# A change to a kernel

A Trainium2 kernel in raw Bass. Each change is traced through the code before it is run; then its result is given, and at the end why.

## The inputs

From the reference program:

~~~python
D_MODEL = 1024
BATCH = 1
SEQ = 512
DEPTH = 1
CHUNK = 64
EPS = 1e-6
D_CONV = D_MODEL
CONV_K = 31
SSM_EXPAND = 2
D_INNER = SSM_EXPAND * D_MODEL
SSM_HEADDIM = 64
SSM_HEADS = D_INNER // SSM_HEADDIM
SSM_GROUPS = 4
SSM_HPG = SSM_HEADS // SSM_GROUPS
SSM_STATE = 128
SSM_CONV_K = 4
N_BRANCHES = 2
IN_GLU = 2 * D_CONV
IN_Z = D_INNER
IN_XBC = D_INNER + 2 * SSM_GROUPS * SSM_STATE
IN_DT = SSM_HEADS
IN_GATE = N_BRANCHES * D_MODEL
D_IN_PROJ = IN_GLU + IN_Z + IN_XBC + IN_DT + IN_GATE
MOE_GROUPS = 8
MOE_EXPERTS_PER_GROUP = 8
N_EXPERTS = MOE_GROUPS * MOE_EXPERTS_PER_GROUP
MOE_TOP_K = 2
D_FF_EXPERT = D_MODEL // 2
MOE_BLOCK = 128
DEPTH_2 = 2
HEAD_DIM = 64
SB_HEADS = 8
SB_WIDTH = SB_HEADS * HEAD_DIM
NSA_HEADS = 8
NSA_KV_HEADS = 2
NSA_GROUP = NSA_HEADS // NSA_KV_HEADS
NSA_WIDTH = NSA_HEADS * HEAD_DIM
NSA_KV_WIDTH = NSA_KV_HEADS * HEAD_DIM
NSA_BRANCHES = 3
CMP_LEN = 32
CMP_STRIDE = 16
CMP_HIDDEN = 256
SEL_BLOCK = 64
SEL_TOP_N = 8
WINDOW = 512
def setup_inputs(seed=0):
    out = dict(first_inputs(seed))
    for name, value in second_inputs(seed + 1).items():
        if name != "x":
            out[name + "_2"] = value
    return out
def setup_inputs(seed=0):
    import zlib
    import numpy as np
    out = dict(_drawn_inputs(seed))
    spreads = {}
    factors = {'b_ada': 2.82,
     'norm1_g': 8.0,
     'cv_dw_b': 8.0,
     'cv_ln_g': 8.0,
     'cv_ln_b': 8.0,
     'ssm_conv_b': 8.0,
     'd_skip': 16.03,
     'ssm_norm_g': 8.0,
     'norm2_g': 6.066,
     'b_grp': 8.0,
     'b_er': 8.0,
     'norm_g_2': 5.763,
     'q_norm_g_2': 8.0,
     'k_norm_g_2': 8.0,
     'cmp_pe_2': 3.986,
     'cmp_b1_2': 8.0}
    for name, (base, spread) in spreads.items():
        noise = np.random.default_rng([zlib.crc32(name.encode()), seed]).standard_normal(out[name].shape)
        drawn = base * np.exp(spread * noise) if base else spread * noise
        out[name] = jnp.asarray(drawn.astype(out[name].dtype))
    for name, factor in factors.items():
        out[name] = (out[name] * factor).astype(out[name].dtype)
    return out
~~~

## The kernel

This version passes the check below. Parts that the changes do not touch are left out, as marked.

~~~python
import itertools
import math
from contextlib import ExitStack
import concourse.bass as bass
from concourse import mybir
F32 = mybir.dt.float32
I32 = mybir.dt.int32
U32 = mybir.dt.uint32
ALU = mybir.AluOpType
ACT = mybir.ActivationFunctionType
AX_X = mybir.AxisListType.X
P = 128
# ... lines 13 to 15 left out
KD = D // P
EPS = 1e-6
CONV_K, SSM_K = 31, 4
D_INNER, HEADS, HD, GROUPS, STATE = 2048, 32, 64, 4, 128
# ... lines 20 to 38 left out
CREDIT = 1
# ... lines 40 to 56 left out
class Chain:
    def __init__(self, eng, sem):
        self.eng, self.sem, self.n, self.base = eng, sem, 0, 0
    def link(self, ins):
        ins.then_inc(self.sem, 1)
        self.n += 1
        self.eng.wait_ge(self.sem, self.base + self.n)
def build(nc, a, out):
    ctx = ExitStack()
    with ctx:
        sems = {}
        def S(name):
            if name not in sems:
                sems[name] = ctx.enter_context(nc.semaphore(name))
            return sems[name]
        def sb(name, cols, dt=F32):
            return ctx.enter_context(nc.sbuf_tensor(name, [P, cols], dt))
        PS = ctx.enter_context(nc.psum_tensor("PS", [P, 8, 512], F32))
# ... lines 75 to 81 left out
        TAIL = sb("TAIL", 10752)
# ... lines 83 to 110 left out
        XP = v3(TAIL[:, 4096:4096 + 3 * 516], 516)
# ... lines 112 to 119 left out
        UB = v3(S1[:, 0:4352], 544)
# ... lines 121 to 139 left out
        N_VEC = len(vec_rows)
# ... lines 141 to 149 left out
        ADA0 = 4
        ADA_AFTER = {7: (4, 5), 11: (6, 7), 15: (8, 9), 19: (10,), 23: (11,)}
        ADA_AT, XBC_AT = {}, {}
        slabs = []
# ... lines 154 to 163 left out
        Z0 = len(slabs)
        slabs += [(cols(w_in, W_Z + 512 * i), "chunk_product", AFTER["z_product"] + 4 * i + 4) for i in range(4)]
        GL0 = len(slabs)
# ... lines 167 to 170 left out
        for cb in range(2):
            slabs.append((cols(w_in, W_GATE + D + 512 * cb), "gate_product", 4 * cb + 4))
            for kh in range(2):
                slabs.append((cols(a["w_ssm_out"][0], 512 * cb, r0=1024 * kh), "ssm_product", 8 * cb + 4 * kh + 4))
        CO0 = len(slabs)
        for half, w_ in enumerate((w_in[:, W_GATE:W_GATE + D], a["w_cv_out"][0])):
            slabs += [(cols(w_, 512 * cb), "chunk_product", AFTER["cvout_product"] + KD * half + 4 * cb + 4) for cb in range(2)]
        MX0 = len(slabs)
        for cb in range(2):
            slabs.append((cols(a["w_mix_out"][0], 512 * cb), "chunk_product", AFTER["mix_product"] + 4 * cb + 4))
        sorted_d = nc.dram_tensor("sorted_rows", [NASG, D], F32).ap()
        y_d = nc.dram_tensor("expert_rows", [NASG + WIN, D], F32).ap()
        BR = sb("BR", 72)
        N2R = v3(S0[:, 0:4096], D)
# ... lines 185 to 232 left out
        def sp_moe(sp):
            def load(b, j, e):
                w = [a["w1"], a["w3"], a["w2"]][j][0]
                src = w[bass.ds(e, 1)].rearrange("o (p k) n -> (o p) (k n)", p=P)
                sem = S(f"slab{(NSLAB1 + j) % NSLOT}_landed") if b == 0 else S(f"odd{j}_landed")
                sp.dma_start(expert_slot(b, j), src).then_inc(sem, 16)
            for j in range(3):
                _, sem, value = slabs[NSLAB1 - NSLOT + j]
                sp.wait_ge(S(sem), value)
                load(0, j, 0)
            sp.wait_ge(S("scattered"), 16 * 8)
            sp.wait_ge(S("vector_milestone"), AFTER["tab_ready"] + 1)
            sp.wait_ge(S("vector_milestone"), AFTER["route_done"] + 1)
            load(1, 0, 1)
            load(1, 1, 1)
            sp.wait_ge(S("transposed"), AFTER["sorted_turned"] + 16)
            load(1, 2, 1)
            with sp.Fori(1, NEXP // 2) as m:
                for b in range(2):
                    e = 2 * m + b
                    end = table(sp, ROW_END, e - 2, 1, MAXW)
                    for j, sem in enumerate(("h1_mm", "h3_mm", "y_part")):
                        sp.wait_ge(S(sem), CREDIT + end)
                        load(b, j, e)
            sp_second(sp)
        def pool_moe(pool):
            pool.wait_ge(S("mix2_ready"), KD)
            pool.wait_ge(S("ssm_product"), 16)
            pool_masks(pool)
            pool.iota(IOI, [[1, NEXP]], base=0, channel_multiplier=0).then_inc(S("iota_ready"), 1)
            pool.wait_ge(S("vector_milestone"), AFTER["pos_ready"] + 1)
            pool.wait_ge(S("n2_rows"), 8)
            for k in range(TOPK):
                for t in range(NT):
                    pool.indirect_dma_start(
                        out=sorted_d, out_offset=bass.IndirectOffsetOnAxis(ap=POS[:, 4 * k + t:4 * k + t + 1], axis=0),
                        in_=N2R[:, t, :], in_offset=None).then_inc(S("scattered"), 16)
            pool.wait_ge(S("n2_ready"), KD)
            pool.dma_start(y_d[NASG:NROW, :], YO).then_inc(S("y_stored"), 16)
            pool.wait_ge(S("vector_milestone"), AFTER["tab_ready"] + 1)
            with pool.Fori(0, NEXP) as e:
                start = table(pool, ROW_START, e, 0, NASG)
                nwin = table(pool, ROW_NWIN, e, 1, T // WIN)
                before = table(pool, ROW_BEFORE, e, 0, MAXW)
                with pool.Fori(0, nwin) as i:
                    w = before + i
                    pool.wait_ge(S("yo_act"), CREDIT + w + 1)
                    pool.wait_ge(S("yo_dve"), CREDIT + w + 1)
                    pool.wait_ge(S("y_stored"), 16 * w + 16)
                    pool.dma_start(y_d[window(start, i), :], YO).then_inc(S("y_stored"), 16)
            pool.wait_ge(S("vector_milestone"), AFTER["rows_complete"] + 1)
            for n in (0, 4, 1, 5, 2, 6, 3, 7):
                pool.indirect_dma_start(out=YG[:, n, :], out_offset=None, in_=y_d[0:NASG, :],
# ... lines 286 to 295 stand in the diff
                t, half = n // 2, n % 2
# ... lines 297 to 319 left out
            for n in range(16):
                j, half = n // 2, n % 2
# ... lines 322 to 332 left out
            with pe.Fori(0, NEXP // 2) as m_:
                for b in range(2):
# ... lines 335 to 339 left out
                    with pe.Fori(0, nwin) as i:
# ... lines 341 to 358 left out
                        pe.wait_ge(S("yp_dve"), CREDIT + w)
# ... lines 360 to 364 left out
                        pe.wait_ge(S("yo_act"), CREDIT + w)
                        pe.wait_ge(S("yo_dve"), CREDIT + w)
                        pe.wait_ge(S("yp_act"), CREDIT + w + 1)
                        mm(PS[0:WIN, 5, :], fold[:, :], YP[:, 0:512], True, True).then_inc(S("yo_mm"), 1)
                        pe.wait_ge(S("yp_dve"), CREDIT + w + 1)
                        mm(PS[0:WIN, 6, :], fold[:, :], YP[:, 512:D], True, True).then_inc(S("yo_mm"), 1)
            for k in range(KD):
# ... lines 372 to 375 left out
                else:
                    total = table(pe, ROW_END, NEXP - 1, 1, MAXW)
                    pe.wait_ge(S("hp_act"), CREDIT + total)
                    pe.wait_ge(S("hp_dve"), CREDIT + total)
                for t in range(NT):
                    m = pe.transpose(PS[:, k % 2, P * t:P * t + P], YG[:, t, P * k:P * k + P], ident[:, :])
                m.then_inc(S("transposed"), 1)
            stats(4, KD)
            pe_second(pe, mm, stats)
        def act_moe(act, square, root):
            act.wait_ge(S("ssm_product"), 16)
            act.dma_start(WR[:, :, 0:NGRP], cols(a["w_grp"][0], 0, NGRP)).then_inc(S("router_landed"), 16)
# ... lines 388 to 414 left out
            with act.Fori(0, NEXP) as e:
                nwin = table(act, ROW_NWIN, e, 1, T // WIN)
                before = table(act, ROW_BEFORE, e, 0, MAXW)
                with act.Fori(0, nwin) as i:
                    w = before + i
                    act.wait_ge(S("h1_mm"), CREDIT + w + 1)
                    act.wait_ge(S("fold_mm"), CREDIT + w)
                    act.activation(HP[:, 0, :], PS[:, 0, :], ACT.Copy).then_inc(S("hp_act"), 1)
                    act.wait_ge(S("fold_mm"), CREDIT + w + 1)
                    act.activation(HS, v3(PS[:, 2, 0:P], WIN), ACT.Silu).then_inc(S("hs_ready"), 1)
                    act.wait_ge(S("y_part"), CREDIT + w + 1)
                    act.wait_ge(S("yo_mm"), CREDIT + 2 * w)
                    act.activation(YP[:, 0:512], PS[:, 3, :], ACT.Copy).then_inc(S("yp_act"), 1)
                    act.wait_ge(S("yo_mm"), CREDIT + 2 * w + 1)
                    act.wait_ge(S("y_stored"), 16 * w + 16)
                    act.activation(YO[:, 0:512], PS[0:WIN, 5, :], ACT.Copy).then_inc(S("yo_act"), 1)
            for k in range(KD):
                act.wait_ge(S("h2_ready"), k + 1)
                square(xT[:, k, :])
            root(4, D, 1)
            act_second(act, square, root)
        def dve_moe(dve, link, rstd, scaled, norm_done):
            dve.wait_ge(S("iota_ready"), 1)
            dve.wait_ge(S("router_landed"), 32)
            link(dve.tensor_copy(IOF, IOI))
            dve.wait_ge(S("logits"), 1)
            link(dve.tensor_tensor(LG, v3(PS[:, 0, 0:288], 72), BR[:, None, :].to_broadcast([P, NT, 72]), ALU.add))
            for t in range(NT):
                link(dve.max(GV[:, t, :], LG[:, t, 0:NGRP]))
                link(dve.max_index(GI[:, t, :], GV[:, t, :], LG[:, t, 0:NGRP]))
# ... lines 445 to 492 left out
            with dve.Fori(0, NEXP // 2) as m_:
                for b in range(2):
# ... lines 495 to 498 left out
                    with dve.Fori(0, nwin) as i:
# ... lines 500 to 509 left out
                        dve.wait_ge(S("y_part"), CREDIT + w + 1)
                        dve.wait_ge(S("yo_mm"), CREDIT + 2 * w)
                        dve.tensor_copy(YP[:, 512:D], PS[:, 4, :]).then_inc(S("yp_dve"), 1)
                        dve.wait_ge(S("yo_mm"), CREDIT + 2 * w + 2)
# ... lines 514 to 516 left out
            dve.wait_ge(S("y_part"), CREDIT + total)
# ... lines 518 to 528 left out
            rstd()
            dve.wait_ge(S("h2_ready"), KD)
            for k in range(KD):
                scaled(xT[:, k, :], xT[:, k, :], COL[:, C_FIN + k:C_FIN + k + 1], "norm_scaled")
            norm_done("norm_scaled", AFTER["x2_ready"] + KD)
            dve_second(dve, link, rstd, scaled, norm_done)
        SLAB2 = NSLAB1 + 3 * (NEXP // 2)
        SQB, RTB = 48, 8
        SQL, RTL, PJL, MGL = 15, 8, 31, 32
        W_KC, W_KW, W_NZ = 4 * 512 + 512, 4 * 512 + 512 + 512, 3352
# ... lines 539 to 581 left out
        def sp_second(sp):
            def w2in(L, c0, n=512):
                return a["w_in_2"][bass.ds(L, 1), :, c0:c0 + n].rearrange("o (k p) n -> (o p) k n", p=P)
            def square_w(name, L, c0):
                return a[name][bass.ds(L, 1), :, c0:c0 + 512].rearrange("o (k p) n -> (o p) k n", p=P)
            def plan(L):
                out_ = [(w2in(L, 0), 512, "pj", 4), (w2in(L, 4 * 512), 512, "pj", 8), (w2in(L, W_KC), 512, "pj", 12)]
                for y in range(2):
                    out_.append((a["cmp_w1_2"][bass.ds(L, 1), y].rearrange("o (l p) n -> (o p) l n", p=P), 256, "hid", y + 1))
                out_.append((w2in(L, W_KW, 280), 280, "pj", 15))
                out_ += [(w2in(L, 512 * i), 512, "pj", 4 * i + 15) for i in range(1, 4)]
                out_.append((w2in(L, W_NZ), 512, "pj", 31))
                for i, (name, c0) in enumerate((("w_up_a_2", 3864), ("w_up_b_2", 4888))):
                    out_.append((a[name][bass.ds(L, 1)].rearrange("o (k p) n -> (o p) k n", p=P), D, "mg", 16 * i + 8))
                    for cb in range(2):
                        out_.append((w2in(L, c0 + 512 * cb), 512, "mg", 16 * i + 12 + 4 * cb))
                for cb in range(2):
                    out_.append((square_w("w_out_2", L, 512 * cb), 512, "xo", 4 * cb + 4))
                return out_
            per = {"pj": PJL, "hid": 2, "mg": MGL, "xo": KD}
            with sp.Fori(0, LAYERS) as L:
                steps = plan(L)
                for j, (src, n, _, _) in enumerate(steps):
                    if j >= NSLOT:
                        _, _, sem, value = steps[j - NSLOT]
                        sp.wait_ge(S(sem), (CREDIT if sem == "xo" else 0) + per[sem] * L + value)
                    else:
                        sp.wait_ge(S("xo"), CREDIT + KD * L)
                        sp.wait_ge(S("gathered"), 16 * 8)
                    i = SLAB2 + j
                    sp.dma_start(v3(slot2(j)[:, 0:src.shape[1] * n], n), src).then_inc(S(f"slab{i % NSLOT}_landed"), 16)
            for t in range(NT):
                sp.wait_ge(S("out_rows"), 2 * t + 2)
                sp.dma_start(out[0].rearrange("(t p) d -> p t d", p=P)[:, t, :], OUTB[:, t, :]).then_inc(S("stored"), 16)
            sp.wait_ge(S("stored"), 16 * NT)
# ... lines 617 to 627 left out
        def pe_second(pe, mm, stats):
            def acc(o, l, r, start, stop=False):
                return pe.matmul(o, l, r, start=start, stop=stop, skip_group_check=True)
            with pe.Fori(0, LAYERS) as L:
# ... lines 632 to 638 stand in the diff
                        for k in range(KD):
# ... lines 640 to 702 left out
                for j, (kind, s, c) in enumerate(items):
# ... lines 704 to 707 left out
                        pe.wait_ge(S("pj_evac"), PJL * L + j - 3)
# ... lines 709 to 714 stand in the diff
                    elif kind == "v":
# ... lines 716 to 836 left out
                for br, y_ in enumerate((YA, YB)):
# ... lines 838 to 848 left out
                    for n in range(KD):
# ... lines 850 to 853 left out
                        for k in range(KD):
# ... lines 855 to 861 stand in the diff
                        w = v3(slot2(16 + n // 4), 512)
# ... lines 863 to 868 stand in the diff
            for n in range(8):
                t, half = n // 2, n % 2
                if n >= 4:
                    pe.wait_ge(S("out_rows"), n - 3)
                for k in range(4):
                    m = pe.transpose(PS[:, n % 4, P * k:P * k + P], xT[:, 4 * half + k, P * t:P * t + P], ident[:, :])
                m.then_inc(S("transposed"), 1)
        def act_second(act, square, root):
            act.wait_ge(S("norm_scaled"), AFTER["x2_ready"] + KD)
            with act.Fori(0, LAYERS) as L:
# ... lines 879 to 984 left out
                def pt_copy(u):
                    n = P * (u % NT + 1)
                    act.wait_ge(S("turned"), 2 * (32 * L + u) + 1)
                    if u >= 2:
                        act.wait_ge(S("unit_out"), 32 * L + u - 1)
                    act.activation(PT_[:, u % 2, 0, 0:n], PS[:, 4, 0:n], ACT.Copy).then_inc(S("pt_act"), 1)
# ... lines 991 to 995 left out
# ... lines 996 to 1010 stand in the diff
                pt_copy(NH * NT - 1)
                for br in range(2):
                    for n in range(KD):
                        jj = 16 * br + n
                        act.wait_ge(S("mg"), MGL * L + jj + 1)
                        if br:
                            act.wait_ge(S("merged"), CREDIT + 2 * KD * L + n + 1)
# ... lines 1018 to 1020 left out
                    for n in range(KD):
                        jj = 16 * br + 8 + n
                        act.wait_ge(S("mg"), MGL * L + jj + 1)
                        act.wait_ge(S("merged"), CREDIT + 2 * KD * L + KD * br + (n - 1 if n >= 2 else 0))
# ... lines 1025 to 1061 left out
        def dve_second(dve, link, rstd, scaled, norm_done):
            dve.wait_ge(S("scalar_milestone"), AFTER["sines"] + 2)
            dve.wait_ge(S("mask_ready"), 3)
            with dve.Fori(0, LAYERS) as L:
# ... lines 1066 to 1203 left out
                def pt_copy(u):
                    n = P * (u % NT + 1)
                    dve.wait_ge(S("turned"), 2 * (32 * L + u) + 2)
                    if u >= 2:
                        dve.wait_ge(S("unit_out"), 32 * L + u - 1)
                    dve.tensor_copy(PT_[:, u % 2, 1, 0:n], PS[:, 5, 0:n]).then_inc(S("pt_dve"), 1)
# ... lines 1210 to 1233 left out
                for br in range(2):
                    for n in range(KD):
                        dve.wait_ge(S("mg_evac"), MGL * L + 16 * br + 9 + n)
                        if br == 0:
                            dve.tensor_tensor(MG[:, n, :], YU[:, n, :], SG[:, n % 2, :], ALU.mult).then_inc(S("merged"), 1)
                        else:
                            ln(dve.tensor_tensor(YU[:, n, :], YU[:, n, :], SG[:, n % 2, :], ALU.mult))
                            dve.tensor_tensor(MG[:, n, :], MG[:, n, :], YU[:, n, :], ALU.add).then_inc(S("merged"), 1)
                for n in range(KD):
                    dve.wait_ge(S("xo"), CREDIT + KD * L + n + 1)
                    dve.tensor_tensor(xT[:, n, :], xT[:, n, :], PS[:, 4 + n % 2, :], ALU.add).then_inc(S("xo_ready"), 1)
                assert chain.n == LAYER_STEPS, chain.n
            for n in range(8):
                dve.wait_ge(S("transposed"), AFTER["out_turned"] + n + 1)
                dve.tensor_copy(OUTB[:, n // 2, 512 * (n % 2):512 * (n % 2) + 512], PS[:, n % 4, :]).then_inc(S("out_rows"), 1)
        block = ctx.enter_context(nc.Block())
# ... lines 1250 to 1255 stand in the diff
                sp.dma_start(v3(slot(i), 512), src).then_inc(S(f"slab{i % NSLOT}_landed"), 16)
            sp_moe(sp)
        @block.gpsimd
        def _(pool):
            for name in CREDITED:
                pool.sem_inc(S(name), CREDIT)
# ... lines 1262 to 1277 left out
            pool.memset(bd64[64:P, 64:P], 1.0).then_inc(S("const_ready"), 1)
            for j in range(P // WIN):
                pool.wait_ge(S("const_ready"), 7 + j)
                select(fold[:, :], [[-1, WIN]], -WIN * j, 1, ALU.not_equal, 1.0)
            pool.wait_ge(S("ada_cols"), ADA0)
            pool.wait_ge(S("xT_ready"), 8)
            for c in range(3):
                pool.memset(XP[:, c, 0:SSM_K - 1], 0.0).then_inc(S("xbc_pad"), 1)
            pool.wait_ge(S("y_mm"), HEADS)
            pool.memset(UB[:, :, 0:CONV_K - 1], 0.0).then_inc(S("u_pad"), 1)
            pool_moe(pool)
        @block.tensor
        def _(pe):
            def mm(o, l, r, start, stop):
                return pe.matmul(o, l, r, start=start, stop=stop)
            stat = [0]
            def stats(bank, n, lhs=ones, first=True, last=True):
# ... lines 1295 to 1300 left out
            pe.wait_ge(S("vec_landed"), 16 * N_VEC)
# ... lines 1302 to 1315 left out
            def ada_columns(n, col):
# ... lines 1317 to 1320 left out
                m.then_inc(S("ada_cols"), 1)
            ada_row(0, 5)
            pe.wait_ge(S("x_landed"), 16)
            for k in range(KD):
                if k >= 3:
                    pe.wait_ge(S("xT_ready"), k - 2)
# ... lines 1327 to 1329 left out
            stats(4, KD)
            for n in range(1, ADA0):
                ada_row(n, 5 + n % 2)
                ada_columns(n - 1, 7 * 512 + 4 * (n - 1))
            ada_columns(ADA0 - 1, 7 * 512 + 4 * (ADA0 - 1))
            def dt_product():
                pe.wait_ge(S("n1_ready"), KD)
                pe.wait_ge(S("small_landed"), 176)
                pe.wait_ge(S("scalar_milestone"), AFTER["cols_ready"] + 1)
                for t in range(NT):
                    for k in range(KD):
                        m = mm(PS[:, 0, HEADS * t:HEADS * t + HEADS], nT[:, k, P * t:P * t + P], WDT[:, k, :],
                               k == 0, k == KD - 1)
                m.then_inc(S("dt_product"), 1)
            def xs_turn(c):
# ... lines 1345 to 1349 left out
# ... lines 1350 to 1356 stand in the diff
                if c == 4:
                    pe.wait_ge(S("vector_milestone"), AFTER["ad_ready"] + 1)
                    for t in range(NT):
                        mm(PS[:, 1, 32 * t:32 * t + 32], tri[:, 0:P], AD[:, t, :], True, True)
                        mm(PS[:, 1, P + 32 * t:P + 32 * t + 32], below[:, :], AD[:, t, :], True, True)
                        mm(PS[0:HEADS, 2, P * t:P * t + P], AD[:, t, :], tri[:, 0:P], True, True)
# ... lines 1363 to 1371 left out
                else:
# ... lines 1373 to 1378 stand in the diff
                    xs_turn(c - 5)
                for n in ADA_AFTER.get(c, ()):
                    pe.wait_ge(S("scalar_milestone"), AFTER["cums_copied"] + 2)
                    ada_row(n, 3 + n % 2)
                    if n > ADA0:
                        ada_columns(n - 1, 2 * 512 + 4 * (n - 1 - ADA0))
            ada_columns(11, 2 * 512 + 4 * (11 - ADA0))
            def group_cb(g, r):
                pe.wait_ge(S("xbc_done"), KX)
                if r >= 2:
# ... lines 1389 to 1410 left out
            def head_y(h):
                pair, half = h // 2, 64 * (h % 2)
# ... lines 1413 to 1422 left out
                m.then_inc(S("y_mm"), 1)
            pe.wait_ge(S("scalar_milestone"), AFTER["cums_copied"] + 2)
            r = 0
            for h in range(HEADS):
# ... lines 1427 to 1431 left out
                if h >= 1:
                    head_y(h - 1)
            head_y(HEADS - 1)
            pe.wait_ge(S("rb_dve"), r)
            pe.wait_ge(S("rb_act"), r)
            pe.wait_ge(S("y_out"), KI)
            for c in range(KI):
                landed(pe, Z0 + c // 4)
                if c >= 3:
                    pe.wait_ge(S("z_silu"), c - 2)
                w = v3(slot(Z0 + c // 4), 512)
# ... lines 1443 to 1491 left out
            def cv_chunks(half, rhs, chunks):
# ... lines 1493 to 1499 stand in the diff
                    else:
                        pe.wait_ge(S("gate_sig"), KD)
                        if n >= 4:
# ... lines 1503 to 1508 stand in the diff
# ... lines 1509 to 1512 left out
            for n in range(1, 5):
                cv_chunks(0, nT, (n,))
# ... lines 1515 to 1527 stand in the diff
            pe_moe(pe, mm, stats)
        @block.scalar
        def _(act):
            for t, r0, src in vec_rows:
                n = src.shape[0]
                act.dma_start(VEC[r0:r0 + n, t, :], src).then_inc(S("vec_landed"), 16)
            act.dma_start(X0, a["x"][0].rearrange("(t p) d -> p t d", p=P)).then_inc(S("x_landed"), 16)
            act.dma_start(WDT, cols(w_in, W_DT, HEADS)).then_inc(S("small_landed"), 16)
            act.dma_start(DTB[:, :], a["dt_bias"].to_broadcast([P, HEADS])).then_inc(S("small_landed"), 16)
            act.dma_start(ALG[:, :], a["a_log"].to_broadcast([P, HEADS])).then_inc(S("small_landed"), 16)
# ... lines 1538 to 1551 left out
            def square(src):
# ... lines 1553 to 1557 left out
            def root(bank, n, count):
# ... lines 1559 to 1570 left out
            def ada_copy(n):
                act.wait_ge(S("ada_rows"), n + 1)
                if n >= 2:
                    act.wait_ge(S("ada_cols"), n - 1)
# ... lines 1575 to 1577 left out
            for k in range(KD):
                act.wait_ge(S("xT_ready"), k + 1)
                square(xT[:, k, :])
            root(4, D, 1)
            for n in range(1, ADA0):
                ada_copy(n)
            for k in range(KD):
                act.wait_ge(S("norm_scaled"), AFTER["n1_scaled"] + k + 1)
                act.activation(nT[:, k, :], nT[:, k, :], ACT.Identity, bias=MOD[:, k:k + 1]).then_inc(S("n1_ready"), 1)
            for c in range(KX + 1):
                for n in ADA_AFTER.get(c - 1, ()):
                    ada_copy(n)
                if c == 2:
# ... lines 1591 to 1598 left out
                if c < KX:
# ... lines 1600 to 1602 left out
                    else:
                        act.wait_ge(S("n1_ready"), KD)
                        act.wait_ge(S("ada_cols"), ADA0)
                    act.activation(XP[:, c % 3, SSM_K - 1:SSM_K - 1 + T], PS[:, 5 + c % 3, :], ACT.Copy) \
                        .then_inc(S("xbc_evac"), 1)
                if c == 3:
                    act.wait_ge(S("cums"), 1)
                    act.activation(LS[:, :], PS[:, 1, 0:2 * P], ACT.Copy).then_inc(S("scalar_milestone"), 1)
                    act.activation(RR[0:HEADS, :], PSF[0:HEADS, 1024:1024 + PACK], ACT.Copy).then_inc(S("scalar_milestone"), 1)
                if c >= 1:
                    act.wait_ge(S("xbc_conv"), c)
                    dst = XS[:, c - 1, :] if c - 1 < KI else BC[:, c - 1 - KI, :]
                    act.activation(dst, CA[:, (c - 1) % 2, :], ACT.Silu, bias=COL[:, C_SCB + c - 1:C_SCB + c]) \
                        .then_inc(S("xbc_done"), 1)
            r = 0
            for h in range(HEADS):
                b = 1536 * (r % 2)
                if h % HPG == 0:
# ... lines 1621 to 1627 left out
                if h >= 2:
                    act.wait_ge(S("y_mm"), h - 1)
# ... lines 1630 to 1635 left out
                    m.then_inc(S("rb_act") if i == 1 else S("off_exp"), 1)
                act.wait_ge(S("rb_dve"), r + 1)
                act.activation(EB[:, h % 2, 0:512], EB[:, h % 2, 0:512], ACT.Exp).then_inc(S("e_ready"), 1)
                r += 1
            act.wait_ge(S("ada_cols"), 12)
            for c in range(KI + 1):
                if c < KI:
                    act.wait_ge(S("chunk_product"), AFTER["z_product"] + c + 1)
# ... lines 1644 to 1672 left out
            root(5, D, 1)
            cv_sigmoid(5)
            for k in range(KD):
                act.wait_ge(S("norm_scaled"), AFTER["v_scaled"] + k + 1)
                act.activation(VB[:, k, :], VB[:, k, :], ACT.Silu, bias=COL[:, C_LNB + k:C_LNB + k + 1]) \
                    .then_inc(S("v_silu"), 1)
            cv_sigmoid(6)
            cv_sigmoid(7)
            for k in range(KD):
                act.wait_ge(S("h_ready"), k + 1)
                square(xT[:, k, :])
            root(4, D, 1)
            for k in range(KD):
                act.wait_ge(S("norm_scaled"), AFTER["n2_scaled"] + k + 1)
                act.activation(nT[:, k, :], nT[:, k, :], ACT.Identity, bias=MOD[:, 24 + k:25 + k]).then_inc(S("n2_ready"), 1)
            act_moe(act, square, root)
        @block.vector
        def _(dve):
            link = Chain(dve, S("dve_step")).link
            norms = [0]
            def rstd():
                norms[0] += 1
                dve.wait_ge(S("rstd_root"), norms[0])
                link(dve.reciprocal(RSTD[:, :], RSTD[:, :]))
            def scaled(dst, src, gain, sem, used=False):
                dve.scalar_tensor_tensor(out=dst, in0=src, scalar=gain, in1=RSTD[:, :], op0=ALU.mult, op1=ALU.mult) \
                    .then_inc(S(sem), 1)
            def norm_done(sem, value):
                dve.wait_ge(S(sem), value)
                dve.memset(SPARE[:, 0:1], 0.0).then_inc(S("rstd_used"), 1)
            for k in range(KD):
                dve.wait_ge(S("transposed"), AFTER["x_turned"] + k + 1)
                dve.tensor_copy(xT[:, k, :], PS[:, 1 + k % 3, :]).then_inc(S("xT_ready"), 1)
            dve.wait_ge(S("ada_cols"), ADA0)
# ... lines 1707 to 1714 left out
            rstd()
            for k in range(KD):
                scaled(nT[:, k, :], xT[:, k, :], MOD[:, 8 + k:9 + k], "norm_scaled")
            norm_done("norm_scaled", AFTER["n1_scaled"] + KD)
            def xdt(c):
                dve.wait_ge(S("transposed"), AFTER["xs_turned"] + c + 1)
                dve.tensor_tensor(XD[:, :, P * c:P * c + P].rearrange("p t (e d) -> p t e d", d=HD),
                                  PS[:, c % 2, :].rearrange("p (t e d) -> p t e d", e=2, d=HD),
                                  DT[:, :, 2 * c:2 * c + 2, None].to_broadcast([P, NT, 2, HD]), ALU.mult) \
                    .then_inc(S("xdt_ready"), 1)
            dve.wait_ge(S("xbc_pad"), 3)
# ... lines 1726 to 1751 left out
            dve.wait_ge(S("ada_cols"), 12)
            dve.tensor_tensor(MOD[:, 16:48], PS[:, 2, 0:32], COL[:, C_BADA + 16:C_BADA + 48], ALU.add) \
                .then_inc(S("vector_milestone"), 1)
            dve.wait_ge(S("vector_milestone"), AFTER["mod_rest"] + 1)
            gain(32, C_N2)
            def masked(h):
                dve.wait_ge(S("e_ready"), h + 1)
                dve.tensor_tensor(EB[:, h % 2, :], EB[:, h % 2, :], CB[:, :], ALU.mult).then_inc(S("m_ready"), 1)
            def y_pair(c):
                dve.wait_ge(S("y_mm"), 2 * c + 2)
# ... lines 1762 to 1764 left out
            for h in range(HEADS):
# ... lines 1766 to 1777 left out
                if h >= 2:
                    dve.wait_ge(S("y_mm"), h - 1)
# ... lines 1780 to 1786 left out
                if h >= 3 and h % 2 == 1:
                    y_pair(h // 2 - 1)
            masked(HEADS - 1)
            y_pair(KI - 1)
            dve.wait_ge(S("y_out"), KI)
            for c in range(KI + 3):
                if c < KI:
                    dve.wait_ge(S("z_silu"), c + 1)
                    dve.tensor_tensor(XS[:, c, :], XS[:, c, :], ZS[:, c % 2, :], ALU.mult).then_inc(S("yz_ready"), 1)
                if c >= 6 and c % 4 == 2:
                    g = (c - 6) // 4
                    rstd()
# ... lines 1799 to 1802 left out
            dve.wait_ge(S("u_pad"), 1)
# ... lines 1804 to 1810 left out
            for n in range(1, KD, 2):
                dve.wait_ge(S("u_ready"), n + 1)
                for k, c in itertools.product(range(CONV_K), (n - 1, n)):
# ... lines 1814 to 1819 left out
                    else:
                        dve.wait_ge(S("tap"), (n // 2) * 2 * (CONV_K - 1) + 2 * (k - 1) + c % 2 + 1)
                        dve.scalar_tensor_tensor(out=VB[:, c, :], in0=UB[:, c, k:k + T], scalar=w_, in1=VB[:, c, :],
                                                 op0=ALU.mult, op1=ALU.add) \
                            .then_inc(S("tap") if k < CONV_K - 1 else S("v_ready"), 1)
            dve.wait_ge(S("m_ready"), HEADS)
# ... lines 1826 to 1836 left out
            for c in range(KD):
                scaled(VB[:, c, :], VB[:, c, :], COL[:, C_LNG + c:C_LNG + c + 1], "norm_scaled")
            norm_done("norm_scaled", AFTER["v_scaled"] + KD)
            for n in range(KD):
                dve.wait_ge(S("cvgate_sig"), n + 1)
                dve.wait_ge(S("chunk_product"), AFTER["cvout_product"] + KD + n + 1)
                link(dve.tensor_tensor(CG[:, n, :], CG[:, n, :], PS[:, n % 4, :], ALU.mult))
                dve.tensor_tensor(MIX[:, n, :], MIX[:, n, :], CG[:, n, :], ALU.add).then_inc(S("mix2_ready"), 1)
            for n in range(KD):
                dve.wait_ge(S("chunk_product"), AFTER["mix_product"] + n + 1)
                dve.scalar_tensor_tensor(out=xT[:, n, :], in0=PS[:, n % 3, :], scalar=MOD[:, 16 + n:17 + n],
                                         in1=xT[:, n, :], op0=ALU.mult, op1=ALU.add).then_inc(S("h_ready"), 1)
            rstd()
            dve.wait_ge(S("h_ready"), KD)
            dve.wait_ge(S("chunk_product"), AFTER["mix_product"] + KD)
            for k in range(KD):
                scaled(nT[:, k, :], xT[:, k, :], MOD[:, 32 + k:33 + k], "norm_scaled")
            norm_done("norm_scaled", AFTER["n2_scaled"] + KD)
            dve_moe(dve, link, rstd, scaled, norm_done)
_INS = ["x", "c", "w_ada", "b_ada", "norm1_g", "w_in", "cv_dw_w", "cv_dw_b", "cv_ln_g", "cv_ln_b", "w_cv_out",
        "ssm_conv_w", "ssm_conv_b", "dt_bias", "a_log", "d_skip", "ssm_norm_g", "w_ssm_out", "w_mix_out",
        "norm2_g", "w_grp", "b_grp", "w_er", "b_er", "w1", "w3", "w2", "final_g", "positions_2", "norm_g_2",
        "w_in_2", "q_norm_g_2", "k_norm_g_2", "cmp_pe_2", "cmp_w1_2", "cmp_b1_2", "cmp_w2_2", "w_up_a_2",
        "w_up_b_2", "w_out_2"]
def kernel(**inputs):
# ... lines 1862 to 1866 left out
    half = HD // 2
# ... lines 1868 to 1876 left out
~~~

## The check

Each version is built for the chip and then run in the instruction-level simulator with its race detector on. The run must end, and the outputs must be finite and agree with the reference within bounds. A version can fail by a data race, a semaphore race, a deadlock, NaN or inf, wrong values, a read of memory that it has not written, or a refusal by the build. The simulator fills memory that was never written with NaN and refuses most reads of bytes that still belong to an earlier tile. The race detector takes semaphore waits and drains, with what follows from them, as order. Queue order serves between TensorE's matmuls and transposes, except in the row-tile case below; on another engine it does not order a compute instruction's write after an earlier compute instruction's read, whatever the distance. It also counts as data races, when nothing orders them, two engines on one PSUM bank and 32-partition quadrant, reads included; two matmuls from different row tiles of one tiling mode into one bank and quadrant; and two Pool instructions in which different Q7 cores both read or both write the same 16 partitions, the cores being counted from each operand's start partition. A wait on an engine's compute instruction covers its earlier compute instructions. Most reads of SBUF or PSUM bytes last written under another tensor's name are refused, padding included.

## Change 1, to the kernel above

~~~diff
--- before.py
+++ after.py
@@ -286,10 +286,11 @@
                                         in_offset=bass.IndirectOffsetOnAxis(ap=POS[:, n:n + 1], axis=0)) \
                     .then_inc(S("gathered"), 16)
         def pe_moe(pe, mm, stats):
-            pe.wait_ge(S("n2_ready"), KD)
             pe.wait_ge(S("router_landed"), 32)
             for t in range(NT):
                 for k in range(KD):
+                    if t == 0:
+                        pe.wait_ge(S("n2_ready"), k + 1)
                     m = mm(PS[:, 0, 72 * t:72 * t + 72], nT[:, k, P * t:P * t + P], WR[:, k, :], k == 0, k == KD - 1)
             m.then_inc(S("logits"), 1)
             for n in range(8):
@@ -632,7 +633,6 @@
                 for k in range(KD):
                     pe.wait_ge(S("square_ready"), SQB + SQL * L + k + 1)
                     mm(PS[:, 7, :], ones[:, :], SQ[:, k % 2, :], k == 0, k == KD - 1).then_inc(S("square_used"), 1)
-                pe.wait_ge(S("n_ready"), KD * L + KD)
                 def tokens(j, sl, c, n, tiles):
                     w = v3(slot2(sl)[:, 0:KD * 280] if sl == 5 else slot2(sl), 280 if sl == 5 else 512)
                     for i, t in enumerate(tiles):
@@ -709,6 +709,8 @@
                     if kind in ("c", "c6"):
                         w = v3(slot2(s)[:, 0:KD * 280], 280) if kind == "c6" else v3(slot2(s), 512)
                         for k in range(KD):
+                            if j == 0:
+                                pe.wait_ge(S("n_ready"), KD * L + k + 1)
                             m = mm(PS[:, j % 4, :], w[:, k, c:c + P], nT[:, k, :], k == 0, k == KD - 1)
                     elif kind == "t":
                         m = tokens(j, s, 0, 512, [c])
@@ -855,7 +857,6 @@
                             m = mm(PS[:, j % 4, :], w[:, k, P * (n % 4):P * (n % 4) + P], nT[:, k, :], k == 0, k == KD - 1)
                         m.then_inc(S("mg"), 1)
                         j += 1
-                pe.wait_ge(S("merged"), CREDIT + 2 * KD * L + 2 * KD)
                 for n in range(KD):
                     if n % 4 == 0:
                         landed2(pe, L, 16 + n // 4)
@@ -863,6 +864,8 @@
                     if n >= 2:
                         pe.wait_ge(S("xo_ready"), KD + KD * L + n - 1)
                     for k in range(KD):
+                        if n == 0:
+                            pe.wait_ge(S("merged"), CREDIT + 2 * KD * L + KD + k + 1)
                         m = mm(PS[:, 4 + n % 2, :], w[:, k, P * (n % 4):P * (n % 4) + P], MG[:, k, :], k == 0, k == KD - 1)
                     m.then_inc(S("xo"), 1)
             pe.wait_ge(S("xo_ready"), KD + KD * LAYERS)
@@ -996,15 +999,14 @@
                 for u in range(NH * NT):
                     h, t = u // NT, u % NT
                     n = P * (t + 1)
+                    if u >= 2:
+                        pt_copy(u - 2)
+                        act.wait_ge(S("turned"), 2 * (32 * L + u - 1))
                     act.wait_ge(S("max_ready"), 32 * L + u + 1)
-                    if u >= 2:
-                        act.wait_ge(S("turned"), 2 * (32 * L + u - 1))
                     for br in range(2):
                         act.activation(PE_[:, u % 2, br, 0:n], PS[:, 2 * br + u % 2, 0:n], ACT.Exp,
                                        bias=MXS[:, u % 2, br:br + 1], scale=SCALE, accum_out=RS[:, u % 2, br:br + 1]) \
                             .then_inc(S("p_ready"), 1)
-                    if u >= 2:
-                        pt_copy(u - 2)
                     if t == 2 and h < NH - 1:
                         cmp_exp(h + 1)
                 pt_copy(NH * NT - 2)
@@ -1250,6 +1252,8 @@
         @block.sync
         def _(sp):
             for i, (src, _, _) in enumerate(slabs):
+                if i == 1:
+                    sp.wait_ge(S("vec_landed"), 16 * N_VEC)
                 if i >= NSLOT:
                     _, sem, value = slabs[i - NSLOT]
                     sp.wait_ge(S(sem), value)
@@ -1350,7 +1354,6 @@
                 for t in range(NT):
                     m = pe.transpose(PS[:, c % 2, P * t:P * t + P], XS[:, c, P * t:P * t + P], ident[:, :])
                 m.then_inc(S("transposed"), 1)
-            pe.wait_ge(S("n1_ready"), KD)
             for c in range(KX):
                 if c == 2:
                     dt_product()
@@ -1373,6 +1376,8 @@
                     pe.wait_ge(S("vector_milestone"), AFTER["mod_ready"] + 1)
                 w = v3(slot(XBC_AT[c // 4]), 512)
                 for k in range(KD):
+                    if c == 0:
+                        pe.wait_ge(S("n1_ready"), k + 1)
                     m = mm(PS[:, 5 + c % 3, :], w[:, k, P * (c % 4):P * (c % 4) + P], nT[:, k, :], k == 0, k == KD - 1)
                 m.then_inc(S("chunk_product"), 1)
                 if 5 <= c < 5 + KI:
@@ -1493,7 +1498,6 @@
                 for n in chunks:
                     landed(pe, CO0 + 2 * half + n // 4)
                     if half:
-                        pe.wait_ge(S("v_silu"), KD)
                         pe.wait_ge(S("cvgate_sig"), KD)
                         if n >= 4:
                             pe.wait_ge(S("mix2_ready"), n - 3)
@@ -1503,6 +1507,8 @@
                             pe.wait_ge(S("cvgate_sig"), n - 3)
                     w = v3(slot(CO0 + 2 * half + n // 4), 512)
                     for k in range(KD):
+                        if half and n == 0:
+                            pe.wait_ge(S("v_silu"), k + 1)
                         m = mm(PS[:, n % 4, :], w[:, k, P * (n % 4):P * (n % 4) + P], rhs[:, k, :], k == 0, k == KD - 1)
                     m.then_inc(S("chunk_product"), 1)
             cv_chunks(0, nT, (0,))
@@ -1515,13 +1521,14 @@
                 stats(5, 2, first=n == 1, last=n == 4)
             cv_chunks(0, nT, range(5, KD))
             cv_chunks(1, VB, range(KD))
-            pe.wait_ge(S("mix2_ready"), KD)
             for n in range(KD):
                 landed(pe, MX0 + n // 4)
                 if n >= 3:
                     pe.wait_ge(S("h_ready"), n - 2)
                 w = v3(slot(MX0 + n // 4), 512)
                 for k in range(KD):
+                    if n == 0:
+                        pe.wait_ge(S("mix2_ready"), max(k + 1, 5))
                     m = mm(PS[:, n % 3, :], w[:, k, P * (n % 4):P * (n % 4) + P], MIX[:, k, :], k == 0, k == KD - 1)
                 m.then_inc(S("chunk_product"), 1)
             stats(4, KD)
~~~

### Trace

1. Hunks in diff order.
 - `pe_moe`: the `n2_ready` wait becomes per k, inside t = 0. Touches nT, WR, bank 0.
 - `pe_second` start: the `n_ready` wait on KD is removed.
 - `items` loop, kinds "c"/"c6": `n_ready` per k at j = 0. Touches nT, banks `j % 4`.
 - `merged` wait on 2*KD removed; per k at n = 0 of the xo product. Touches MG, banks 4 and 5.
 - `act_second`: `pt_copy(u - 2)` and the `turned` wait move ahead of `max_ready` and Exp. Touches PT_, PE_, RS, banks 0 to 5.
 - `sync`: `vec_landed` wait before slab 1.
 - First projection: `n1_ready` per k at c = 0. Touches nT, banks 5 to 7.
 - `cv_chunks`: `v_silu` per k at n = 0 of half 1. Touches VB, banks 0 to 3.
 - Mix product: `mix2_ready` at `max(k + 1, 5)`. Touches MIX, banks 0 to 2.

2. Router product. Scalar writes `nT[:, k, :]` and increments `n2_ready` once for each k, in order. At t = 0, k = 0 the wait is 1, at k = 3 it is 4, at k = 7 it is 8; t = 1..3 follow the last wait.
 Could bank 0 still be read by Vector from the mix product? Mix chunks 0, 3, 6 used bank 0, and Vector's reads increment `h_ready`. Vector's `dve.wait_ge(S("h_ready"), KD)` precedes the `scaled` calls that feed `norm_scaled`, which Scalar waits on before its first `n2_ready`. So `n2_ready` = 1 already implies that all eight reads are done. Closed.

3. Layer projection. The new wait is `KD * L + k + 1`: 1..8 at L = 0, 9..16 at L = 1. The old total was `KD * L + KD`, so eight increments per layer agree with it.
 Is tile k complete at count k + 1? The producer of `n_ready` lies in lines left out. Norm loops elsewhere run in k order with one increment for each tile.
 Does j = 0 reach the guarded branch? The `items` list is left out. The first plan entry releases slab 0 at `pj` 4, so its columns form the first four items; whether item 0 is kind "c" cannot be read off the printed lines. If it were "t", the guard would never run, but nothing printed shows that.
 Bank 0 at j = 0: any scaled tile needs the inverse root over all eight squares, so the first `n_ready` follows the whole statistic, and with it the reads that produced xT from banks 0 and 1 or, in later layers, the `xo_ready` increments. The bank hazard closes.

4. Output product of the layer. Vector increments `merged` eight times for br = 0 and eight times for br = 1, the latter after `MG[:, n, :]` is final. The wait is `CREDIT + 16L + 8 + k + 1`: with CREDIT 1 and L = 0 it is 10 at k = 0, 13 at k = 3, 17 at k = 7. The old value was 1 + 16 = 17, so the last agrees, and value 10 means that MG tile 0 is summed.
 Does starting bank 4 early collide? Scalar and Vector still have merge tiles to do. The merge lines printed on Vector read only SBUF (`SG`, `YU`, `MG`). The mg products sit in `j % 4`, banks 0 to 3, so Scalar's evacuations stay there. Banks 4 and 5 were last read by the two `pt_copy` functions, whose results feed the attention outputs that the mg products consume. Chunk n = 1 comes after the wait for 17, and n = 2 has its `xo_ready` wait. Closed.

5. Attention reorder, hazards first. Old order at u: `max_ready`, `turned`, Exp pair, `pt_copy(u - 2)`. New: `pt_copy(u - 2)`, `turned`, `max_ready`, Exp pair.
 Exp(u) overwrites `PE_[:, u % 2]` and `RS[:, u % 2]`. The wait `turned >= 2 * (32L + u - 1)`, both transposes of unit u - 2, is still in front of it. At u = 2 that is 2, at u = 31 it is 60. MXS and the score banks stay behind `max_ready`. Closed.
 `pt_copy(u - 2)` reads bank 4 after `turned >= 2(u - 2) + 1` and writes `PT_[:, u % 2, 0]` after `unit_out >= u - 3` (from u = 4). Both waits travel inside the function. At u = 2 and 3 the slots have no waiter in either version, and unit 0's transposes already lie after all earlier layer work. Counts: u = 2..31 copies units 0..29, and the tail copies 30 and 31. No unit is skipped.

6. Attention reorder, deadlock. Can `pt_copy(u - 2)` now wait on something that needs Exp(u)? Its `turned` need is weaker than what Exp(u) already required. The new element is `unit_out >= u - 3`, the end of unit u - 4.
 Take u = 4: `pt_copy(2)` needs unit 0 finished. By then Scalar has issued Exp 0..3 and `pt_copy` 0 and 1. Unit 0's product needs both copies of PT_ slot 0. Vector's copy of unit 0 needs only turned(0).
 Where does TensorE place it? Turn(4) reuses bank 4 after `pt_copy(3)`, which needs unit 1 finished; the earlier program would itself have hung were the products of units 0 and 1 behind turn(4). The transposes of unit 4 are the direct consumers of Exp(4), so unit 0 precedes them. A score product waiting for Exp(4)'s bank would belong to unit 6, six units ahead of unit 0 with only two score slots. The TensorE and Vector loops are left out, so this is strong rather than complete; no cycle appears. `cmp_exp` remains after both, in the same relative order to `pt_copy`.

7. Sync wait. Scalar's first instructions are the `vec_rows` DMAs, unconditional, each adding 16; the wait asks for the total 16 * N_VEC. The Trainium skill's DMA page says that only the full count means landed data; the total leaves no mixed reading. Slab 0 goes out earlier, and nothing in those DMAs depends on slabs. Closed.

8. First projection. c = 0, k = 0 writes bank 5 after `n1_ready` 1. The earlier occupants of bank 5 are rows 0 and 2, copied out before the `ada_columns` that use them. Bank 6 held rows 1 and 3, before `ada_columns(3)`. Bank 7 is read into MOD, which the `scaled` calls use as gain, so `n1_ready` 1 follows that read; c = 2 comes after all eight waits. `dt_product` has its own `n1_ready` wait. Closed.

9. Conv output. `cvgate_sig >= KD` stays. Scalar issues `cv_sigmoid(6)` and `cv_sigmoid(7)` after all eight `v_silu` activations, and the TensorE wait therefore covers them; the new waits 1..8 are satisfied on arrival. Half 1 runs `range(KD)`, so n = 0 is met first. Closed.

10. Mix product. Vector reads `PS[:, n % 4, :]` through a linked multiply, then increments `mix2_ready`. Bank 0 is read at n = 0 and n = 4. Would k + 1 alone have collided? Yes, at k = 0 Vector could still be due to read n = 4 from bank 0, but `max(k + 1, 5)` gives 5,5,5,5,5,6,7,8. At 5, the bank 0 read of n = 4 is over; Vector then reads banks 1, 2, 3 for n = 5, 6, 7 while TensorE writes bank 0. MIX tiles 0..4 are final at 5 and tile k at k + 1. Chunk n = 1 into bank 1 follows the wait for 8. Closed.

11. Weighing. The riskiest new access is the early write of bank 0 in the mix product, closed by `max(k + 1, 5)`; next is the earlier `pt_copy`, whose own `turned` and `unit_out` waits travel with it. The open remainder is the unseen `n_ready` producer, the kind of item 0 and the unseen attention order on TensorE and Vector. No printed line shows a failure, so the forecast is a pass.

Verdict before the run: it passes the check (chance of passing: 87 in 100).

### Result

The version passed the check.

## Why change 1 passed

A near version failed with a data race:

~~~text
PsumBankConflict: PSUM bank conflict (core 0): PE WRITE(PS) and the earlier DVE READ(PS) both use PSUM bank 0, partitions 0-31, and nothing orders them: the earlier instruction is DVE instruction #649 and engine PE is only synchronized with DVE instructions through #648.
Prior Instruction I-8339 : DVE TensorTensor wait:S[chunk_product]>=69 out=[dt.float32@S0_set+2048:[[8192, 128], [1, 512]]] in=[dt.float32@S0_set+2048:[[8192, 128], [1, 512]], dt.float32@PS_set:[[4096, 128], [1, 512]]] op=AluOpType.mult  update:S[dve_step]++1
[cut]
~~~

From that version to this one (the hunks that bear on the fault; 22 others are left out):

~~~diff
--- before.py
+++ after.py
@@ -1544,10 +1529,9 @@
                 for k in range(KD):
                     if n == 0:
-                        pe.wait_ge(S("mix2_ready"), k + 1)
+                        pe.wait_ge(S("mix2_ready"), max(k + 1, 5))
                     m = mm(PS[:, n % 3, :], w[:, k, P * (n % 4):P * (n % 4) + P], MIX[:, k, :], k == 0, k == KD - 1)
                 m.then_inc(S("chunk_product"), 1)
             stats(4, KD)
-            if upto > 7:
-                pe_moe(pe, mm, stats)
+            pe_moe(pe, mm, stats)
         @block.scalar
         def _(act):
~~~

The weakest place is the first mix chunk. In `cv_chunks`, chunk n lands in bank `n % 4`, so Vector reads bank 0 at n = 0 and again at n = 4. The mix product opens in bank 0 too, and the whole-tensor wait on `mix2_ready` before it is gone.

`pe.wait_ge(S("mix2_ready"), max(k + 1, 5))` keeps it right. Vector links the multiply that reads PSUM, then increments `mix2_ready` on the add, so count 5 means the n = 4 read is complete. The waits run 5,5,5,5,5,6,7,8, and `MIX` tile k is also final at k + 1.

The near version had plain `k + 1`. Its TensorE already held count 4 from `pe.wait_ge(S("mix2_ready"), n - 3)` at n = 7, so the waits at k = 0..3 added nothing. The message fits: synchronized through #648, likely the n = 3 add, while #649 is the multiply reading bank 0, at offset 2048 = 4 * 512, so n = 4.

The deciding rule, in the check and on the Trainium skill's PSUM page, is that two engines may not touch one bank and quadrant unordered, whatever the bytes.

On a chip. No chip run of this version is shown, and a pass in the simulator leaves that open.

The trace in hindsight. Step 10 decided it: it asked whether `k + 1` alone would collide, named the n = 4 read of bank 0, and closed on `max(k + 1, 5)`. The near run shows exactly that collision. Its "at k = 0 Vector could still be due to read n = 4" holds, since TensorE had count 4 only.

No step that bears on the verdict is false. Step 1 lists banks 0 to 5 for `act_second`, but the moved Scalar lines read only banks 0 to 4; bank 5 is read by Vector's `pt_copy`.

Step 3 rested on left-out lines (the `n_ready` producer and `items`), and step 6 on the unseen TensorE and Vector attention order. The pass settles both for the check: no stale nT read, and no deadlock from the earlier `pt_copy`. Step 5's "unit 0's transposes already lie after all earlier layer work" was likewise unprinted.

To carry over. When a wait for a whole tensor is split into per-tile waits, list what else the old wait ordered. Here it also freed the output PSUM bank, so the first count must cover the last read of that bank as well as the first operand tile.
